# A change to a kernel

A Trainium2 kernel in raw Bass. Each change is traced through the code before it is run; then its result is given, and at the end why.

## The inputs

From the reference program:

~~~python
D_MODEL = 1024
BATCH = 1
SEQ = 512
DEPTH = 2
N_MIXERS = 2
HEAD_DIM = 64
N_Q_HEADS = D_MODEL // HEAD_DIM
N_KV_HEADS = N_Q_HEADS // 4
GROUP = N_Q_HEADS // N_KV_HEADS
ROT_DIM = HEAD_DIM // 4
ROPE_THETA = 500000.0
WINDOW = 128
BLOCK = 128
IDX_HEADS = 8
IDX_DIM = 64
IDX_ROT_DIM = IDX_DIM // 4
TOPK_MAX = 256
D_FF = 4 * D_MODEL
EPS = 1e-6
N_A = (DEPTH + 1) // 2
N_B = DEPTH // 2
QD = N_Q_HEADS * HEAD_DIM
KVD = N_KV_HEADS * HEAD_DIM
A_IN = QD + 2 * KVD
B_SPLITS = [QD, QD + KVD, QD + 2 * KVD, QD + 2 * KVD + IDX_HEADS * IDX_DIM,
            QD + 2 * KVD + IDX_HEADS * IDX_DIM + IDX_DIM]
B_IN = B_SPLITS[-1] + IDX_HEADS
kernel_name = "hybrid_swa_sink_dsa_trunk"
_drawn_inputs = setup_inputs
def setup_inputs(seed: int = 0) -> dict:
    key = jax.random.key(seed)
    ks = jax.random.split(key, 10)
    f32 = jnp.float32
    x = jax.random.normal(ks[0], (BATCH, SEQ, D_MODEL), f32)
    positions = jnp.broadcast_to(jnp.arange(SEQ, dtype=jnp.int32)[None, :], (BATCH, SEQ))
    norm_gains = 1.0 + 0.05 * jax.random.normal(ks[1], (DEPTH, 4, D_MODEL), f32)
    w_mlp_up = jax.random.normal(ks[2], (DEPTH, D_MODEL, D_FF), f32) * D_MODEL ** -0.5
    w_mlp_down = jax.random.normal(ks[3], (DEPTH, D_FF, D_MODEL), f32) * D_FF ** -0.5
    a_w_in = jax.random.normal(ks[4], (N_A, D_MODEL, A_IN), f32) * D_MODEL ** -0.5
    a_w_out = jax.random.normal(ks[5], (N_A, QD, D_MODEL), f32) * QD ** -0.5
    a_sinks = 0.5 * jax.random.normal(ks[6], (N_A, N_Q_HEADS), f32)
    b_w_in = jax.random.normal(ks[7], (N_B, D_MODEL, B_IN), f32) * D_MODEL ** -0.5
    b_w_out = jax.random.normal(ks[8], (N_B, QD, D_MODEL), f32) * QD ** -0.5
    return {"x": x, "positions": positions, "norm_gains": norm_gains,
            "w_mlp_up": w_mlp_up, "w_mlp_down": w_mlp_down,
            "a_w_in": a_w_in, "a_w_out": a_w_out, "a_sinks": a_sinks,
            "b_w_in": b_w_in, "b_w_out": b_w_out}
def setup_inputs(seed=0):
    import zlib
    import numpy as np
    out = dict(_drawn_inputs(seed))
    spreads = {}
    factors = {'a_sinks': 2.935}
    for name, (base, spread) in spreads.items():
        noise = np.random.default_rng([zlib.crc32(name.encode()), seed]).standard_normal(out[name].shape)
        drawn = base * np.exp(spread * noise) if base else spread * noise
        out[name] = __import__('jax').numpy.asarray(drawn.astype(out[name].dtype))
    for name, factor in factors.items():
        out[name] = (out[name] * factor).astype(out[name].dtype)
    return out
~~~

## The kernel

This version passes the check below. Parts that the changes do not touch are left out, as marked.

~~~python
import concourse.bass as bass
from concourse import mybir
from contextlib import ExitStack
P = 128
D, SEQ, DEPTH = 1024, 512, 2
NH, NKV, HD = 16, 4, 64
GROUP = NH // NKV
FF = 4 * D
IDX_HEADS, IDX_DIM = 8, 64
TOPK = min(256, SEQ // 4)
EPS = 1e-6
KT = D // P
# ... lines 13 to 19 left out
UNIT = 4 * 512
# ... lines 21 to 24 left out
IDX_COLS = 88
# ... lines 26 to 41 left out
AT = counts()
# ... lines 43 to 45 left out
STEPS = [(layer, i, g) for layer in range(2) for i in range(NB) for g in range(NKV)]
# ... lines 47 to 64 left out
def hybrid_trunk(nc, x, positions, gains, w_up, w_down, a_in, a_out, sinks, b_in, b_out, consts, out):
# ... lines 66 to 68 left out
    with ctx:
        def sb(name, shape, dt=f32):
            return ctx.enter_context(nc.sbuf_tensor(name, shape, dt))
        def sem(name):
            return ctx.enter_context(nc.semaphore(name))
        xT = sb("xT", [P, KT, SEQ])
        in_hi, in_lo = sb("in_hi", [P, KT, SEQ], f32r), sb("in_lo", [P, KT, SEQ], f32r)
# ... lines 76 to 90 left out
        ones = sb("ones", [P, P])
# ... lines 92 to 94 left out
        banks = [ctx.enter_context(nc.psum_tensor(f"bank{i}", [P, 512], f32)) for i in range(8)]
        ident, rot_t, inv_freq = const[:, 0:P], const[:, P:2 * P], const[:, 2 * P:2 * P + 1]
# ... lines 97 to 124 left out
        half_used = sem("half_used")
        tile_done, tile_out = sem("tile_done"), sem("tile_out")
        gains_t, gains_out = sem("gains_t"), sem("gains_out")
        x_t, x_ready = sem("x_t"), sem("x_ready")
        in_hi_done, in_lo_done = sem("in_hi_done"), sem("in_lo_done")
        sq_done, sq_added, sq_zero = sem("sq_done"), sem("sq_added"), sem("sq_zero")
        ssq_done, ms_done, rstd_done = sem("ssq_done"), sem("ms_done"), sem("rstd_done")
        diag_done, rb_done, rb_out = sem("diag_done"), sem("rb_done"), sem("rb_out")
# ... lines 133 to 154 left out
        NORM = {"in0": 0, "post0": 1, "mlp0": 2, "mlp_post0": 3, "qi": 4, "post1": 5, "mlp1": 6, "mlp_post1": 7}
# ... lines 156 to 163 left out
        def o_place(t, N):
            _, i, g = STEPS[N]
# ... lines 166 to 175 left out
        def _(sp):
            def load(u, src, it=0, d_it=0):
                slot = u % 2
                dst = w_raw[:, slot, :].rearrange("p (k n) -> p k n", k=4)
                if u >= 2:
                    sp.wait_ge(w_lo_done, it * d_it + (u - 1))
                for a in range(2):
                    sp.dma_start(dst[64 * a:64 * a + 64], src(a)).then_inc(w_in[slot], 16)
# ... lines 184 to 186 left out
            for j in range(NB):
                sp.dma_start(x_rows[:, j, :], x[j * P:(j + 1) * P, :]).then_inc(x_in, 16)
            def load_out(name, w):
                u0 = AT[name][0]
# ... lines 191 to 196 left out
            def load_mlp(layer):
                u0 = AT[f"mlp{layer}"][0]
                def quarter(q, it):
                    for j in range(MLP_UNITS):
                        g, h = (j % 4) // 2, j % 2
                        if j < 4:
                            rows, cols = slice(512 * h, 512 * h + 512), bass.ds(q * 1024 + 512 * g, 512)
                            w = w_up[layer]
                        else:
                            rows, cols = bass.ds(q * 1024 + 512 * h, 512), slice(512 * g, 512 * g + 512)
                            w = w_down[layer]
                        v = w[rows, cols].rearrange("(k p) n -> p k n", p=P)
                        load(u0 + j, lambda a: v[64 * a:64 * a + 64], it, MLP_UNITS)
# ... lines 210 to 221 left out
            sp.wait_ge(w_lo_done, u - 1)
            sp.dma_start(dst[:, :, 0:IDX_DIM], b_in[:, c0:c0 + IDX_DIM].rearrange("(k p) n -> p k n", p=P)).then_inc(w_in[u % 2], 16)
# ... lines 224 to 230 left out
            for half in range(2):
                for j in range(NB):
                    sp.wait_ge(out_v, half * NB + j + 1)
                    sp.dma_start(out[j * P:(j + 1) * P, half * 512:half * 512 + 512],
                                 out_rows[:, j, half * 512:half * 512 + 512]).then_inc(out_in, 16)
            sp.wait_ge(out_in, 16 * 2 * NB)
        @block.gpsimd
        def _(pool):
            nc.gpsimd.memset(band[:], 0.0).then_inc(setup_g, 1)
            nc.gpsimd.memset(ones[:], 1.0).then_inc(setup_g, 1)
# ... lines 241 to 245 left out
            def norm_sums(n):
                if n:
                    pool.wait_ge(ssq_done, n)
                if n == NORM["post1"]:
# ... lines 250 to 259 left out
            def rope_first(name, m):
                R = ROPE_AT[name] + m
                rows = IDX_COLS if name == "ki" else P
# ... lines 263 to 274 left out
            for layer in range(DEPTH):
                norm_sums(NORM[("in0", "qi")[layer]])
                pool.wait_ge(cs_done, 2 * layer + 2)
                if layer:
                    for m in range(4):
                        rope_first("qi", m)
                    for m in range(4):
                        rope_add("qi", m)
# ... lines 283 to 294 left out
                norm_sums(NORM[f"post{layer}"])
                norm_sums(NORM[f"mlp{layer}"])
                pool.wait_ge(upd, (2 * layer + 1) * KT)
                nc.gpsimd.memset(y, 0.0).then_inc(y_zero, 1)
                norm_sums(NORM[f"mlp_post{layer}"])
        @block.scalar
        def _(act):
# ... lines 302 to 308 left out
            def split(u, done, heads=False, cols=UNIT, it=0, d_it=0):
                slot = u % 2
                act.wait_ge(w_in[slot], it * (16 * d_it) + 32 * (u // 2 + 1))
                unit_free(u, done)
                if heads:
                    s = w_raw[:, slot, :].rearrange("p (k a r c) -> p k a r c", k=4, a=2, r=4)
                    d = w_hi[:, slot, :].rearrange("p (k r a c) -> p k r a c", k=4, a=2, r=4)
                    for a in range(2):
                        last = nc.scalar.activation(d[:, :, :, a, :], s[:, :, a, :, :], ACT.Copy)
                else:
                    last = nc.scalar.activation(w_hi[:, slot, 0:cols], w_raw[:, slot, 0:cols], ACT.Copy)
                last.then_inc(w_hi_done, 1)
            def feed(n, pre, layer, which, k):
                act.wait_ge(x_ready, n * KT + k + 1)
                nc.scalar.activation(in_hi[:, k, :], xT[:, k, :], ACT.Copy, scale=gain(layer, which, k)).then_inc(in_hi_done, 1)
            def square(norm, src, k):
                if k >= 2:
                    act.wait_ge(sq_added, norm * (KT - 1) + k - 1)
                elif norm:
                    act.wait_ge(ssq_done, norm)
                nc.scalar.activation(sq[:, k % 2, :], src, ACT.Square).then_inc(sq_done, 1)
            def rb_copy(pre, norm):
                act.wait_ge(rb_done, norm + 1)
                nc.scalar.activation(rb[:], banks[rb_bank(norm)][:], ACT.Copy).then_inc(rb_out, 1)
            def copy_raw(name, m):
# ... lines 334 to 337 left out
                rows = IDX_COLS if name == "ki" else P
                nc.scalar.activation(raw[0:rows, R % 4, :], banks[T % 8][0:rows, :], ACT.Copy).then_inc(raw_out, 1)
# ... lines 340 to 344 left out
            def hi_v(name, m):
                V = V_AT[name] + m
                act.wait_ge(vt_done, V + 1)
                bank = banks[(AT[name][1] + 10 + m) % 8]
                nc.scalar.activation(v_place(v_hi, m), bank[:].rearrange("p (j a c) -> p j a c", j=NB, a=2),
# ... lines 350 to 366 left out
            def pt_high(K):
# ... lines 368 to 370 left out
                nc.scalar.activation(pt_hi[:, K % PT_PLACES, :], banks[att_bank(K >= PT_AT[16], 4 + K % 2)][:], ACT.Copy).then_inc(pt_hi_done, 1)
            def o_high(N):
                act.wait_ge(pv_done, PT_AT[N + 1])
                nc.scalar.activation(o_place(in_hi, N), banks[att_bank(N >= 16, 6 + (N // 2) % 2)][:].rearrange("p (r n) -> p r n", r=GROUP),
                                     ACT.Copy).then_inc(o_hi_done, 1)
            def attention(layer):
                base = 16 * layer
                for j in range(19):
# ... lines 379 to 388 left out
                    for c in range(2):
                        for K in blocks_of(base, j - 1, c, c + 1):
                            pt_high(K)
                        if j < 16:
# ... lines 393 to 399 stand in the diff
                        for f in fs:
# ... lines 401 to 408 stand in the diff
                        sp(j)
                    if not (last and layer):
# ... lines 411 to 417 stand in the diff
                for k in range(KT):
                    act.wait_ge(tile_out, t0 + MLP_TILES * (QUARTERS - 1) + 8 + k + 1)
                    square(NORM[f"mlp_post{layer}"], y[:, k, :], k)
            def feed_all(name, n, layer, which):
# ... lines 422 to 431 stand in the diff
            nc.scalar.activation(cos_arg, ang, ACT.Abs).then_inc(trig, 1)
            act.wait_ge(trig, 2)
            nc.scalar.activation(cos[:], cos_arg, ACT.Sin, bias=half_pi, scale=-1.0).then_inc(trig, 1)
            for layer in range(DEPTH):
# ... lines 436 to 441 stand in the diff
                    uk, tk, _ = AT["ki"]
                    split(uq + 1, (tile_done, tq))
                    feed_all("qi", 2, 1, 0)
                    act.wait_ge(setup_v, SETUP_OPS + 1)
                    split(uk, (half_used, gq + 1), cols=KT * IDX_COLS)
                    rb_copy(2, NORM["qi"])
                    for m in range(4):
                        copy_raw("qi", m)
                    split(u0, (tile_done, tq + 4), heads=True)
                    split(u0 + 1, (tile_done, tk + 1), heads=True)
                    for m in range(4):
                        hi_rope("qi", m)
                    copy_raw("ki", 0)
                    hi_rope("ki", 0)
                    act.wait_ge(rope_hi, ROPE_AT["ki"] + 1)
                    act.wait_ge(rope_lo, ROPE_AT["ki"] + 1)
# ... lines 458 to 464 stand in the diff
                        hi_rope(name, m)
                    for m in (range(4 * g, 4 * g + 4) if g < 2 else (9,)):
                        copy_raw(name, m)
                    if g == 1 or not layer and g == 0:
                        split(u0 + 2 * g + 3, (tile_done, t0 + 4 * g + 4), heads=g < 1)
                    if layer and g == 0:
                        for X in range(8 * (NB - 1)):
                            if X == 8:
                                split(u0 + 3, (tile_done, t0 + 4), heads=True)
# ... lines 474 to 477 left out
                            nc.scalar.activation(relu[:, X % 2, 0:W], banks[idx_bank(X)][:, 0:W], ACT.Relu).then_inc(idx_relu, 1)
# ... lines 479 to 483 left out
                split(u0 + 7, (tile_done, t0 + 12))
                u0, t0, g0 = AT[f"out{layer}"]
                for g in range(OUT_GROUPS):
                    split(u0 + 2 * g + 2, (half_used, g0 + g + 1))
                    for k in range(4 * g, 4 * g + 4):
                        act.wait_ge(tile_out, t0 + k + 1)
# ... lines 490 to 496 stand in the diff
            def split(u, done, heads=False, cols=UNIT, it=0, d_it=0):
                slot = u % 2
                dve.wait_ge(w_hi_done, it * d_it + (u + 1))
                if heads:
                    s = w_raw[:, slot, :].rearrange("p (k a r c) -> p k a r c", k=4, a=2, r=4)
                    h = w_hi[:, slot, :].bitcast(f32).rearrange("p (k r a c) -> p k r a c", k=4, a=2, r=4)
                    d = w_lo[:, slot, :].rearrange("p (k r a c) -> p k r a c", k=4, a=2, r=4)
                    for a in range(2):
                        last = nc.vector.tensor_tensor(d[:, :, :, a, :], s[:, :, a, :, :], h[:, :, :, a, :], ALU.subtract)
                else:
                    last = nc.vector.tensor_tensor(w_lo[:, slot, 0:cols], w_raw[:, slot, 0:cols],
                                                   w_hi[:, slot, 0:cols].bitcast(f32), ALU.subtract)
                last.then_inc(w_lo_done, 1)
            def feed_lo(n, layer, which, k):
                dve.wait_ge(in_hi_done, n * KT + k + 1)
                nc.vector.scalar_tensor_tensor(out=in_lo[:, k, :], in0=xT[:, k, :], scalar=gain(layer, which, k),
                                               in1=in_hi[:, k, :].bitcast(f32), op0=ALU.mult,
                                               op1=ALU.subtract).then_inc(in_lo_done, 1)
            def stats(norm):
                dve.wait_ge(ssq_done, norm + 1)
                nc.vector.tensor_scalar(ms, banks[ssq_bank(norm)][:, 0:NB], 1.0 / D, EPS, ALU.mult, ALU.add).then_inc(ms_done, 1)
                dve.wait_ge(rstd_done, norm + 1)
                for j in range(NB):
                    nc.vector.tensor_scalar(diag[:, j, :], ident, rstd[:, j:j + 1], None, ALU.mult).then_inc(diag_done, 1)
            def update(norm, n, layer, which, nxt, u=None):
                dve.wait_ge(rb_done, norm + 1)
                for k in range(KT + 1):
                    if k < KT:
                        if k >= 2:
                            dve.wait_ge(x_ready, n * KT + k - 1)
                        nc.vector.scalar_tensor_tensor(out=tmp_a[:, k % 2, :], in0=y[:, k, :], scalar=gain(layer, which, k),
                                                       in1=banks[rb_bank(norm)][:], op0=ALU.mult, op1=ALU.mult).then_inc(upd, 1)
                    if k and nxt:
                        feed_lo(n, *nxt, k - 1)
                    if k == 4 and nxt:
                        split(u, None)
                    if k < KT:
                        dve.wait_ge(upd, (n - 1) * KT + k + 1)
                        nc.vector.tensor_tensor(xT[:, k, :], xT[:, k, :], tmp_a[:, k % 2, :], ALU.add).then_inc(x_ready, 1)
# ... lines 536 to 539 left out
            def rope_turned(name, m):
                T, R = AT[name][1] + m, ROPE_AT[name] + m
                rows = IDX_COLS if name == "ki" else P
# ... lines 543 to 545 left out
                nc.vector.tensor_tensor(turned[0:rows, R % 2, :], banks[T % 8][0:rows, :], sin_r[0:rows], ALU.mult).then_inc(tile_out, 1)
            def rope_add(name, m):
                R = ROPE_AT[name] + m
                rows = IDX_COLS if name == "ki" else P
# ... lines 550 to 558 left out
            def rope_tiles(name, ms, between):
                last = None
                for m in ms:
# ... lines 562 to 564 left out
                    if last is not None:
                        rope_low(name, last)
                    last = m
                rope_low(name, last)
            def masked(N, r):
# ... lines 570 to 582 left out
                nc.vector.tensor_tensor_reduce(out=probs[:, s, r, 0:W], in0=banks[att_bank(layer, r)][:, 0:W], in1=mask, scale=-SCALE,
# ... lines 584 to 606 left out
            def pt_low(K):
                dve.wait_ge(pt_hi_done, K + 1)
                nc.vector.tensor_tensor(pt_lo[:, K % PT_PLACES, :], banks[att_bank(K >= PT_AT[16], 4 + K % 2)][:], pt_hi[:, K % PT_PLACES, :].bitcast(f32),
                                        ALU.subtract).then_inc(pt_lo_done, 1)
            def o_low(N):
                pair = N // 2
                dve.wait_ge(o_hi_done, pair + 1)
                nc.vector.tensor_tensor(o_place(in_lo, N), banks[att_bank(N >= 16, 6 + pair % 2)][:].rearrange("p (r n) -> p r n", r=GROUP),
                                        o_place(in_hi, N).bitcast(f32), ALU.subtract).then_inc(o_lo_done, 1)
# ... lines 616 to 654 left out
            def index_scores(u):
                dve.wait_ge(wi_t, 1)
                nc.vector.tensor_scalar(wi[:], banks[AT["ki"][1] % 8][:, 0:NB * IDX_COLS].rearrange(
                    "p (j c) -> p j c", j=NB)[:, :, WI_AT:WI_AT + IDX_HEADS], IDX_SCALE, None, ALU.mult).then_inc(wi_out, 1)
                dve.wait_ge(wi_out, 1)
                for X in range(8 * (NB - 1)):
# ... lines 661 to 663 left out
                    if X == 8:
                        split(u, None, heads=True)
# ... lines 666 to 676 left out
                    nc.vector.tensor_tensor(v, v, own, ALU.add).then_inc(top_v, 1)
                top_n[0] += NB - 1
                top_wait()
# ... lines 680 to 686 stand in the diff
                        dve.wait_ge(act_hi_done, it * HID + (h0 + f + 1))
                        nc.vector.tensor_tensor(act_lo[:, f, :], tmp_b[:, f % 3, :], act_hi[:, f, :].bitcast(f32),
                                                ALU.subtract).then_inc(act_lo_done, 1)
                    def hidden(f):
                        dve.wait_ge(tile_done, it * MLP_TILES + (t0 + f + 1))
                        nc.vector.tensor_tensor(tmp_a[:, f % 2, :], banks[(t0 + f) % 8][:], rb[:], ALU.mult).then_inc(tile_out, 1)
                        dve.wait_ge(tile_out, it * MLP_TILES + (t0 + f + 1))
                        if not (isinstance(it, int) and it * HID + h0 + f < 3):
                            dve.wait_ge(act_lo_done, it * HID + (h0 + f - 2))
                        nc.vector.scalar_tensor_tensor(out=tmp_b[:, f % 3, :], in0=tmp_a[:, f % 2, :], scalar=0.0,
                                                       in1=tmp_a[:, f % 2, :], op0=ALU.max, op1=ALU.mult).then_inc(relu2, 1)
                    def down(k):
# ... lines 699 to 710 stand in the diff
                        if f % 4:
                            low(f - 1)
                    low(7)
                    sp(5)
                    sp(6)
                    dve.wait_ge(y_zero, layer + 1)
                    dve.wait_ge(tile_out, it * MLP_TILES + (t0 + 8))
                    for k in range(4):
                        down(k)
                    sp(7)
                    if not (last and layer):
                        sp(8)
                    for k in range(4, 8):
# ... lines 724 to 730 stand in the diff
            nc.vector.memset(half_neg, -0.5).then_inc(setup_v, 1)
            nc.vector.memset(small[:, 12:13], PI / 2).then_inc(setup_v, 1)
            nc.vector.memset(ceiling, -NEG).then_inc(setup_v, 1)
# ... lines 734 to 736 left out
            nc.vector.tensor_copy(gT[:], banks[7][:, 0:DEPTH * 4 * KT]).then_inc(gains_out, 1)
            dve.wait_ge(gains_out, 1)
            for k in range(KT + 1):
                if k < KT:
                    dve.wait_ge(x_t, k + 1)
                    nc.vector.tensor_copy(xT[:, k, :], banks[x_bank(k)][:]).then_inc(x_ready, 1)
                if k:
# ... lines 744 to 750 stand in the diff
            dve.wait_ge(small_in, 32)
            n = [0]
            def link(ins):
# ... lines 754 to 758 left out
            link(nc.vector.tensor_scalar(ang, ang, inv_freq, None, ALU.mult))
            link(nc.vector.tensor_scalar(turns, ang, 1.0 / (2 * PI), ROUND, ALU.mult, ALU.add))
            link(nc.vector.tensor_scalar(turns, turns, -ROUND, None, ALU.add))
# ... lines 762 to 772 stand in the diff
                else:
# ... lines 774 to 781 stand in the diff
                    split(u0 + 1, None, heads=True)
                    rope_tiles("qi", range(4), None)
                    rope_turned("ki", 0)
# ... lines 785 to 792 stand in the diff
                else:
                    split(u0 + 3, None, heads=True)
                split(u0 + 4, None)
                rope_tiles(name, range(4), between)
                split(u0 + 5, None)
                if layer:
                    for _ in range(5):
                        top_round((1, 2))
                split(u0 + 6, None)
                rope_tiles(name, range(4, 8), between)
                def scaled_v(m):
                    R = ROPE_AT[name] + 10 + m
                    dve.wait_ge(tile_done, t0 + 10 + m + 1)
                    dve.wait_ge(rope_lo, R - 4 + 1)
                    nc.vector.tensor_tensor(roped[:, R % 4, :], banks[(t0 + 10 + m) % 8][:], rb[:], ALU.mult).then_inc(v_scaled, 1)
# ... lines 808 to 815 left out
                for m in range(2):
                    dve.wait_ge(v_hi_done, V_AT[name] + m + 1)
                    nc.vector.tensor_tensor(v_place(v_lo, m), banks[(t0 + 10 + m) % 8][:].rearrange(
# ... lines 819 to 829 left out
                split(u0 + 7, None)
                u0, t0, g0 = AT[f"out{layer}"]
                for g in range(OUT_GROUPS):
                    split(u0 + 2 * g + 2, None)
                    for k in range(4 * g, 4 * g + 4):
                        dve.wait_ge(tile_done, t0 + k + 1)
                        nc.vector.tensor_copy(y[:, k, :], banks[(t0 + k) % 8][:]).then_inc(tile_out, 1)
                    if g == 0:
                        split(u0 + 3, None)
# ... lines 839 to 846 stand in the diff
                update(NORM[f"mlp_post{layer}"], 2 * layer + 2, layer, 3, (1, 0) if layer == 0 else None,
                       AT["qi"][0] + 1)
            for half in range(2):
                for j in range(NB):
                    dve.wait_ge(out_t, half * NB + j + 1)
                    nc.vector.tensor_copy(out_rows[:, j, half * 512:half * 512 + 512], banks[(AT["end"][1] + half * 4 + j) % 8][:]).then_inc(out_v, 1)
        @block.tensor
        def _(pe):
            def three(bank, whi, wlo, xhi, xlo, start, stop):
                nc.tensor.matmul(bank, whi, xhi, start=start, stop=False)
                nc.tensor.matmul(bank, wlo, xhi, start=False, stop=False)
                return nc.tensor.matmul(bank, whi, xlo, start=False, stop=stop)
            def unit(u, t0, h, xs, k_ready, it=0, d_u=0, d_t=0, fresh=False, before={}, after={}):
                slot = u % 2
                hi = w_hi[:, slot, :].rearrange("p (k n) -> p k n", k=4)
                lo = w_lo[:, slot, :].rearrange("p (k n) -> p k n", k=4)
                pe.wait_ge(w_lo_done, it * d_u + (u + 1))
                order = [(k, m) for k in range(4) for m in range(4)] if fresh else [(k, m) for m in range(4) for k in range(4)]
                seen = set()
                for n, (k, m) in enumerate(order):
                    kk = 4 * h + k
                    if k not in seen:
                        k_ready(kk)
                        seen.add(k)
                    if k == 0 and m in before:
                        before[m]()
                    if h == 0 and k == 0 and t0 + m >= 8:
                        pe.wait_ge(tile_out, it * d_t + (t0 + m - 7))
                    ins = three(banks[(t0 + m) % 8][:], hi[:, k, m * P:(m + 1) * P], lo[:, k, m * P:(m + 1) * P],
                                xs[0][:, kk, :], xs[1][:, kk, :], h == 0 and k == 0, h == 1 and k == 3)
                    if h == 0 and n == 15:
                        ins.then_inc(half_used, 1)
                    if h == 1 and k == 3:
                        ins.then_inc(tile_done, 1)
                    if k == 3 and m in after:
                        after[m]()
            def ssq(norm):
                pe.wait_ge(sq_added, (norm + 1) * (KT - 1))
                pe.wait_ge(sq_done, (norm + 1) * KT)
                for j in range(NB):
                    col = banks[ssq_bank(norm)][:, j:j + 1]
                    nc.tensor.matmul(col, sq_sum[:, j * P:(j + 1) * P], ones[:, 0:1], start=True, stop=False)
                    ins = nc.tensor.matmul(col, sq[:, (KT - 1) % 2, j * P:(j + 1) * P], ones[:, 0:1], start=False, stop=True)
                ins.then_inc(ssq_done, 1)
            def spread(norm):
                for j in range(NB):
# ... lines 893 to 898 stand in the diff
                T, R = AT[name][1] + m, ROPE_AT[name] + m
                rows = IDX_COLS if name == "ki" else P
                pe.wait_ge(raw_out, R + 1)
                nc.tensor.matmul(banks[T % 8][0:rows, :], rot_t[0:rows, 0:rows], raw[0:rows, R % 4, :], start=True, stop=True).then_inc(rot_done, 1)
            def scores(N):
# ... lines 904 to 910 left out
                for r in range(GROUP):
# ... lines 912 to 914 left out
                    ins = three(banks[att_bank(layer, r)][:, 0:W], act_hi[rows, t, qs], act_lo[rows, t, qs],
                                k_hi[rows, p, k0:k0 + W], k_lo[rows, p, k0:k0 + W], True, True)
                    ins.then_inc(s_ready, 1)
            def transposes(N, K):
# ... lines 919 to 928 left out
                for r in range(GROUP):
                    ins = nc.tensor.transpose(banks[att_bank(layer, 4 + K % 2)][:, r * P:(r + 1) * P], probs[:, N % 3, r, c * P:(c + 1) * P], ident)
                ins.then_inc(pt_ready, 1)
            def weighted(N, K):
# ... lines 933 to 937 left out
                first, last = g % 2 == 0 and kb == kbs[0], g % 2 == 1 and kb == kbs[-1]
                if N == 16 * layer:
                    pe.wait_ge(tile_out, AT[f"in{layer}"][1] + 12)
                if first and pair >= 2:
                    pe.wait_ge(o_lo_done, pair - 1)
                c = 2 * HD * g + (HD if g % 2 == 0 else 0)
                three(banks[att_bank(layer, 6 + pair % 2)][:], v_hi[:, kb, c:c + P], v_lo[:, kb, c:c + P],
                      pt_hi[:, K % PT_PLACES, :], pt_lo[:, K % PT_PLACES, :], first, last).then_inc(pv_done, 1)
# ... lines 946 to 958 left out
            def mlp(layer):
                u0, t0, g0 = AT[f"mlp{layer}"]
                h0 = layer * QUARTERS * HID
                n = 2 * layer + 1
                def quarter(it, first):
                    for g in range(2):
                        for h in range(2):
                            before, after = {}, {}
                            if first and (g, h) == (0, 1):
                                after = norm_steps(NORM[f"mlp{layer}"])
                            if first and (g, h) == (1, 0):
                                before = {2: lambda: pe.wait_ge(rb_out, n + 1)}
                            unit(u0 + 2 * g + h, t0 + 4 * g, h, (in_hi, in_lo),
                                 lambda k: pe.wait_ge(in_lo_done, n * KT + k + 1), it, MLP_UNITS, MLP_TILES,
                                 fresh=first and (g, h) == (0, 0), before=before, after=after)
                    for g in range(2):
                        for h in range(2):
                            unit(u0 + 4 + 2 * g + h, t0 + 8 + 4 * g, h, (act_hi, act_lo),
                                 lambda k: pe.wait_ge(act_lo_done, it * HID + (h0 + k + 1)), it, MLP_UNITS, MLP_TILES)
# ... lines 978 to 985 stand in the diff
            pe.wait_ge(gains_out, 1)
            for k in range(KT):
                if k >= 4:
                    pe.wait_ge(x_ready, k - 3)
                for j in range(NB):
                    ins = nc.tensor.transpose(banks[x_bank(k)][:, j * P:(j + 1) * P], x_rows[:, j, k * P:(k + 1) * P], ident)
                ins.then_inc(x_t, 1)
            pe.wait_ge(setup_g, 4)
            for layer in range(DEPTH):
                name = f"in{layer}"
                u0, t0, g0 = AT[name]
                n = 2 * layer
                fed = lambda k: pe.wait_ge(in_lo_done, n * KT + k + 1)
                if layer:
                    uq, tq, _ = AT["qi"]
                    uk, tk, _ = AT["ki"]
                    unit(uq, tq, 0, (in_hi, in_lo), fed, fresh=True)
                    unit(uq + 1, tq, 1, (in_hi, in_lo), fed, after=norm_steps(NORM["qi"]))
                    pe.wait_ge(w_lo_done, uk + 1)
                    pe.wait_ge(tile_out, tk - 7)
                    hi = w_hi[:, uk % 2, 0:KT * IDX_COLS].rearrange("p (k n) -> p k n", k=KT)
                    lo = w_lo[:, uk % 2, 0:KT * IDX_COLS].rearrange("p (k n) -> p k n", k=KT)
                    for k in range(KT):
                        ins = three(banks[tk % 8][0:IDX_COLS, :], hi[:, k, :], lo[:, k, :], in_hi[:, k, :], in_lo[:, k, :], k == 0, k == KT - 1)
                    ins.then_inc(tile_done, 1)
                    for m in range(4):
                        rotate("qi", m)
                for g in range(A_IN_GROUPS):
                    rb_read = {m: lambda: pe.wait_ge(rb_out, n + 1)
                               for m in ((1,) if layer and g == 0 else (2,) if not layer and g == 1 else ())}
                    unit(u0 + 2 * g, t0 + 4 * g, 0, (in_hi, in_lo), fed, fresh=not layer and g == 0, before=rb_read)
                    if g == 0 and layer:
                        rotate("ki", 0)
                    elif g:
                        for m in range(4 * g - 4, 4 * g):
                            rotate(name, m)
                    after = {}
                    if g == 0 and layer == 0:
                        after = norm_steps(NORM["in0"])
                    elif g == 2:
                        after = {2: lambda: rotate(name, 8), 3: lambda: rotate(name, 9)}
                    unit(u0 + 2 * g + 1, t0 + 4 * g, 1, (in_hi, in_lo), fed, after=after)
                    if g == 0 and layer:
                        R = ROPE_AT["ki"]
                        pe.wait_ge(rope_done, R + 1)
                        for j in range(NB):
                            ins = nc.tensor.transpose(banks[tk % 8][:, j * IDX_COLS:(j + 1) * IDX_COLS],
                                                      roped[0:IDX_COLS, R % 4, j * P:(j + 1) * P], ident[0:IDX_COLS, 0:IDX_COLS])
# ... lines 1034 to 1037 left out
                        for X in range(8 * (NB - 1)):
                            b, hd = X // 8 + 1, X % 8
                            rows = slice(64 * (hd % 2), 64 * (hd % 2) + 64)
                            if X < 4:
                                pe.wait_ge(tile_out, AT["qi"][1] + 5)
# ... lines 1043 to 1045 left out
                            three(banks[idx_bank(X)][:, 0:W], act_hi[rows, hd // 2, qs], act_lo[rows, hd // 2, qs],
                                  pt_hi[rows, 0, 0:W], pt_lo[rows, 0, 0:W], True, True).then_inc(idx_ready, 1)
                        pe.wait_ge(idx_relu, 8 * (NB - 1))
                for m in range(2):
                    R = ROPE_AT[name] + 10 + m
                    pe.wait_ge(v_scaled, V_AT[name] + m + 1)
                    for j in range(NB):
                        ins = nc.tensor.transpose(banks[(t0 + 10 + m) % 8][:, j * P:(j + 1) * P], roped[:, R % 4, j * P:(j + 1) * P], ident)
                    ins.then_inc(vt_done, 1)
                attention(layer)
                u0, t0, g0 = AT[f"out{layer}"]
                pe.wait_ge(o_lo_done, 8 * (layer + 1))
# ... lines 1058 to 1065 stand in the diff
                if k == 0:
                    pe.wait_ge(tile_out, AT["end"][1])
                if k == 4:
                    pe.wait_ge(x_ready, 5 * KT)
                for j in range(NB):
                    ins = nc.tensor.transpose(banks[(AT["end"][1] + (k // 4) * 4 + j) % 8][:, (k % 4) * P:(k % 4 + 1) * P], xT[:, k, j * P:(j + 1) * P], ident)
# ... lines 1072 to 1105 left out
~~~

## The check

Each version is built for the chip and then run in the instruction-level simulator with its race detector on. The run must end, and the outputs must be finite and agree with the reference within bounds. A version can fail by a data race, a semaphore race, a deadlock, NaN or inf, wrong values, a read of memory that it has not written, or a refusal by the build. The simulator fills memory that was never written with NaN and refuses most reads of bytes that still belong to an earlier tile.

## Change 1, to the kernel above

~~~diff
--- before.py
+++ after.py
@@ -393,7 +393,7 @@
                             expo(N, 2 + c)
             def mlp(layer):
                 u0, t0, g0 = AT[f"mlp{layer}"]
-                def quarter(it, last):
+                def quarter(it, last, first=False):
                     def sp(j):
                         split(u0 + j, mlp_used(it, j - 2, t0, g0), it=it, d_it=MLP_UNITS)
                     def hid(fs):
@@ -401,8 +401,11 @@
                             act.wait_ge(relu2, it * HID + (layer * QUARTERS * HID + f + 1))
                             nc.scalar.activation(act_hi[:, f, :], tmp_b[:, f % 3, :], ACT.Copy).then_inc(act_hi_done, 1)
                     sp(2)
-                    hid(range(0, 4))
+                    if first:
+                        rb_copy(2 * layer + 1, NORM[f"mlp{layer}"])
+                    hid(range(0, 2))
                     sp(3)
+                    hid(range(2, 4))
                     sp(4)
                     hid(range(4, 8))
                     for j in (5, 6, 7):
@@ -411,7 +414,7 @@
                         sp(8)
                     if not last:
                         sp(9)
-                quarter(0, False)
+                quarter(0, False, first=True)
                 with act.Fori(1, QUARTERS - 1) as it:
                     quarter(it, False)
                 quarter(QUARTERS - 1, True)
@@ -422,10 +425,14 @@
                 for k in range(KT):
                     feed(n, PRE[name], layer, which, k)
                     square(NORM[name], xT[:, k, :], k)
-            split(0, None, heads=True)
-            split(1, None, heads=True)
             act.wait_ge(gains_out, 1)
-            feed_all("in0", 0, 0, 0)
+            for k in range(KT):
+                feed(0, 0, 0, 0, k)
+                if k == 1:
+                    split(0, None, heads=True)
+                if k == 5:
+                    split(1, None, heads=True)
+                square(NORM["in0"], xT[:, k, :], k)
             act.wait_ge(setup_v, 2)
             act.wait_ge(trig_v, TRIG_OPS)
             nc.scalar.activation(sin[:], ang, ACT.Sin).then_inc(trig, 1)
@@ -436,6 +443,7 @@
                 name = f"in{layer}"
                 u0, t0, g0 = AT[name]
                 if layer == 0:
+                    split(u0 + 2, (half_used, g0 + 1), heads=True)
                     rb_copy(0, NORM["in0"])
                 else:
                     uq, tq, gq = AT["qi"]
@@ -458,7 +466,8 @@
                     act.dma_start(pt_hi[64:128, 0, :].bitcast(f32), pt_hi[0:64, 0, :].bitcast(f32)).then_inc(ki_dup, 16)
                     act.dma_start(pt_lo[64:128, 0, :].bitcast(f32), pt_lo[0:64, 0, :].bitcast(f32)).then_inc(ki_dup, 16)
                 for g in range(A_IN_GROUPS):
-                    split(u0 + 2 * g + 2, (half_used, g0 + g + 1), heads=g < 1)
+                    if g or layer:
+                        split(u0 + 2 * g + 2, (half_used, g0 + g + 1), heads=g < 1)
                     for m in range(4 * g - 4, 4 * g) if g else ():
                         if m == 7:
                             copy_raw(name, 8)
@@ -490,7 +499,6 @@
                         square(NORM[f"post{layer}"], y[:, k, :], k)
                     split(u0 + 2 * g + 3, (tile_done, t0 + 4 * g + 4))
                 feed_all(f"mlp{layer}", 2 * layer + 1, layer, 2)
-                rb_copy(2 * layer + 1, NORM[f"mlp{layer}"])
                 mlp(layer)
         @block.vector
         def _(dve):
@@ -680,7 +688,7 @@
             def mlp(layer):
                 u0, t0, g0 = AT[f"mlp{layer}"]
                 h0 = layer * QUARTERS * HID
-                def quarter(it, last):
+                def quarter(it, last, first=False):
                     def sp(j):
                         split(u0 + j, None, it=it, d_it=MLP_UNITS)
                     def low(f):
@@ -699,12 +707,16 @@
                         dve.wait_ge(tile_done, it * MLP_TILES + (t0 + 8 + k + 1))
                         nc.vector.tensor_tensor(y[:, k, :], y[:, k, :], banks[(t0 + k) % 8][:], ALU.add).then_inc(tile_out, 1)
                     sp(2)
+                    if first:
+                        stats(NORM[f"mlp{layer}"])
+                        dve.wait_ge(rb_out, 2 * layer + 2)
                     for f in range(4):
+                        if f == 3:
+                            sp(3)
                         hidden(f)
                         if f % 4:
                             low(f - 1)
                     low(3)
-                    sp(3)
                     sp(4)
                     for f in range(4, 8):
                         hidden(f)
@@ -724,7 +736,7 @@
                         down(k)
                     if not last:
                         sp(9)
-                quarter(0, False)
+                quarter(0, False, first=True)
                 with dve.Fori(1, QUARTERS - 1) as it:
                     quarter(it, False)
                 quarter(QUARTERS - 1, True)
@@ -744,7 +756,7 @@
                     if k == 1:
                         dve.wait_ge(x_ready, 1)
                     feed_lo(0, 0, 0, k - 1)
-                if k == 4:
+                if k == 3:
                     split(0, None, heads=True)
             split(1, None, heads=True)
             dve.wait_ge(const_in, 32)
@@ -762,11 +774,12 @@
             for c in TWO_PI_PARTS:
                 link(nc.vector.scalar_tensor_tensor(out=ang, in0=turns, scalar=-c, in1=ang, op0=ALU.mult, op1=ALU.add))
             link(nc.vector.tensor_scalar(ang, ang, PI_IN, -PI_IN, ALU.min, ALU.max))
-            stats(NORM["in0"])
             for layer in range(DEPTH):
                 name = f"in{layer}"
                 u0, t0, g0 = AT[name]
                 if layer == 0:
+                    split(u0 + 2, None, heads=True)
+                    stats(NORM["in0"])
                     dve.wait_ge(trig, 3)
                     dve.wait_ge(rb_out, 1)
                     scaled_tables(0)
@@ -774,8 +787,8 @@
                     uk = AT["ki"][0]
                     gap = w_raw[:, uk % 2, 0:KT * IDX_COLS].rearrange("p (k n) -> p k n", k=KT)[:, :, IDX_DIM:WI_AT]
                     nc.vector.memset(gap, 0.0).then_inc(setup_v, 1)
+                    split(uk, None, cols=KT * IDX_COLS)
                     stats(NORM["qi"])
-                    split(uk, None, cols=KT * IDX_COLS)
                     dve.wait_ge(rb_out, 3)
                     scaled_tables(1)
                     split(u0, None, heads=True)
@@ -785,8 +798,8 @@
                     rope_add("ki", 0)
                     rope_low("ki", 0)
                 between = (lambda: top_round((1, 2))) if layer else None
-                split(u0 + 2, None, heads=True)
                 if layer:
+                    split(u0 + 2, None, heads=True)
                     index_scores(u0 + 3)
                     for _ in range(4):
                         top_round((1, 2, 3))
@@ -839,8 +852,6 @@
                 dve.wait_ge(tile_out, t0 + 8)
                 stats(NORM[f"post{layer}"])
                 update(NORM[f"post{layer}"], 2 * layer + 1, layer, 1, (layer, 2), u0 + 5)
-                stats(NORM[f"mlp{layer}"])
-                dve.wait_ge(rb_out, 2 * layer + 2)
                 mlp(layer)
                 dve.wait_ge(tile_out, AT[f"mlp{layer}"][1] + 64)
                 stats(NORM[f"mlp_post{layer}"])
@@ -893,6 +904,15 @@
                     pe.wait_ge(diag_done, NB * norm + j + 1)
                     ins = nc.tensor.matmul(banks[rb_bank(norm)][:, j * P:(j + 1) * P], ones[:], diag[:, j, :], start=True, stop=True)
                 ins.then_inc(rb_done, 1)
+            def stay_warm(bank, n):
+                for _ in range(n):
+                    nc.tensor.matmul(bank, in_hi[:, 0, 0:P], in_hi[:, 0, :], start=True, stop=True)
+            def post_norm(norm, bank):
+                stay_warm(bank, 8)
+                ssq(norm)
+                stay_warm(bank, 9)
+                spread(norm)
+                stay_warm(bank, 14)
             def norm_steps(norm):
                 return {0: lambda: ssq(norm), 2: lambda: spread(norm)}
             def rotate(name, m):
@@ -978,8 +998,7 @@
                 quarter(0, True)
                 with pe.Fori(1, QUARTERS) as it:
                     quarter(it, False)
-                ssq(NORM[f"mlp_post{layer}"])
-                spread(NORM[f"mlp_post{layer}"])
+                post_norm(NORM[f"mlp_post{layer}"], banks[t0 % 8][:])
             pe.wait_ge(const_in, 32)
             nc.tensor.transpose(banks[7][:, 0:DEPTH * 4 * KT], g_rows[:], ident[0:DEPTH * 4 * KT, 0:DEPTH * 4 * KT]).then_inc(gains_t, 1)
             pe.wait_ge(x_in, 16 * NB)
@@ -1058,8 +1077,7 @@
                 for g in range(OUT_GROUPS):
                     for h in range(2):
                         unit(u0 + 2 * g + h, t0 + 4 * g, h, (in_hi, in_lo), lambda k: None)
-                ssq(NORM[f"post{layer}"])
-                spread(NORM[f"post{layer}"])
+                post_norm(NORM[f"post{layer}"], banks[t0 % 8][:])
                 mlp(layer)
             for k in range(KT):
                 pe.wait_ge(x_ready, 4 * KT + k + 1)
~~~

### Trace

1. The hunks in order.
- ACT `mlp.quarter`: gains `first`. `rb_copy` goes after `sp(2)`, and `hid(0..3)` is cut around `sp(3)` (`rb`, `act_hi`, `w_hi`).
- ACT start: `split(0)` and `split(1)` move inside the feeds (`w_hi`, `in_hi`, `sq`).
- ACT layer 0: `split(u0 + 2)` comes before `rb_copy(0)`, with the loop guard `if g or layer`. The old mlp `rb_copy` is removed.
- DVE `mlp.quarter`: `stats` and the `rb_out` wait go after `sp(2)`; `sp(3)` goes before `hidden(3)`.
- DVE start: `split(0)` at k == 3. `stats("in0")` follows `split(u0 + 2)`; `split(uk)` precedes `stats("qi")`; the layer-1 `split(u0 + 2)` keeps its place under `if layer`. The old mlp stats and wait are removed.
- PE: new `stay_warm` and `post_norm`. These matmuls read `in_hi[:, 0, :]` and write `banks[t0 % 8]`, with no increment. They replace the `ssq`/`spread` pairs after the out projection and after the MLP.

2. Startup: do ACT and DVE cross? ACT runs feed 0, square 0, feed 1, `split(0)`, square 1, feed 2. DVE at k=3 copies x tile 3, runs `feed_lo(2)` (which needs `in_hi_done` 3) and then `split(0)`, which needs `w_hi_done` 1. ACT has raised that right after feed 1. ACT's feed 2 needs `x_ready` 3, and DVE raises it at k=2. At k=5 ACT has fed six tiles and then runs `split(1)`; DVE asks for it only after its loop. Squares from k=2 wait on `sq_added`, which the pool raises from squares already issued. No cycle appears.

3. Layer 0 input: could DVE's `split(u0 + 2)` before `stats` starve PE? ACT's split waits for `half_used` at g0 + 1, raised by unit u0. That unit needs `w_lo_done` 1 and `in_lo_done` up to 4. PE reaches `spread` inside unit u0 + 1, where it waits for `diag_done`. By then unit u0 has finished, so ACT splits, DVE splits, and `stats` follows. The `trig_v` operations precede this on DVE. The order closes, and the guard leaves exactly one ACT split of this unit against one DVE split.

4. Layer 1 `qi`: ACT already runs `split(uk)` before `rb_copy(2)`. DVE now splits `uk` before stats; the ACT split requires `half_used` at gq + 1, from the first `qi` unit, which precedes `norm_steps`. The `gap` memset still comes before ACT's wait on `setup_v`. This is ordered.

5. First MLP quarter. DVE's `sp(2)` needs ACT's `sp(2)`; `mlp_used` is left out, but its argument is unit j−2, that is unit 0, which PE runs without needing `rb`. Then `stats` feeds `spread` in unit 1, ACT copies `rb`, and DVE passes `rb_out` 2·layer+2 before `hidden(0)`. At f=1 `low(0)` needs `act_hi_done` 1, and at f=2 `low(1)` needs 2; ACT's `hid(0..1)` gives both. At f=3 DVE needs ACT's `sp(3)`, issued right after `hid(0..1)`. Then `hidden(3)` waits for `act_lo_done` 1, from `low(0)`. ACT's `hid(2..3)` follows. A middle quarter runs the same order without the norm. No deadlock follows from the visible lines.

6. Moved `rb_copy`: does anyone still read `rb` or its bank? The write moves later, and its DVE readers `hidden` come after the `rb_out` wait. PE's wait `before={2: ...rb_out, n + 1}` in unit (1,0) needs only `sp(2)` first, which both engines issued before the norm. This closes.

7. First `stay_warm(bank, 8)` after the out projection writes bank t0 % 8. Is DVE's `tensor_copy(y[:, 0, :], banks[t0 % 8])` finished? The `tile_out` waits in the units with m=4..7 reach only t0−3..t0, so they do not cover tile t0. However, the last unit, u0 + 3, waits for `w_lo_done` at u0 + 4. DVE issues `split(u0 + 3)` after its g=0 copies k=0..3, and the Trainium skill (TensorE page) gives VectorE a strict FIFO. That wait orders the read before the write.

8. The same question for the MLP. Tile t0+8 of the last quarter lies in bank t0 % 8 and is read by `down(0)`. PE's last unit waits for the split of `sp(7)`, issued after `down(0..3)`. The bank is ordered. Whether `ssq_bank` or `rb_bank` shares this bank is decided by left-out lines and is set aside.

9. Operands: `in_hi` is f32r in SBUF, the stationary slice is [128,128], the moving slice is [128,512], and the output is one 2 KiB bank. `in_hi[:, 0, :]` was written by `o_high` or by an earlier feed. It is legal and written.

10. Now the read of `in_hi[:, 0, :]` over time. `post_norm` issues 8 matmuls, `ssq`, 9 matmuls, `spread`, then 14. `spread` ends with `ins.then_inc(rb_done, 1)`. The first 17 precede that increment on PE, and matmuls complete in program order. What orders the last 14 against the next writer?

11. Follow layer 0, norm `post0` = 1. DVE's `update` waits for `rb_done` 2, writes `tmp_a[:, 0, :]` and increments `upd`, adds into `xT[:, 0, :]`, and brings `x_ready` to 1·8+1 = 9. ACT's `feed(1, ..., k=0)` has one wait, `act.wait_ge(x_ready, n * KT + k + 1)` = 9, and then writes `in_hi[:, 0, :]`. This chain starts at `rb_done`, before the 14 matmuls. They carry no `then_inc`, and no wait in `update` or `feed` depends on a later PE event. PE reads `in_hi[:, 0, 0:P]` and `in_hi[:, 0, :]` while ACT may write the same bytes.

12. Does another wait hide it? ACT's preceding square on `y` depends on `tile_out`, which is older. In time, two DVE operations on 512 elements take roughly 1.3 µs by the skill's VectorE formula, while 14 matmuls with N=512 take about 14·215 ns = 3 µs even when warm at the bf16 rate. The write falls inside the reads.

13. Other trips: norm `mlp_post0` has the same tail, and `feed_all("qi", 2, 1, 0)` writes `in_hi[:, 0, :]` after `x_ready` 17; `post1` repeats it at `x_ready` 25. `mlp_post1` has no following feed. The values in bank t0 % 8 are overwritten by later groups that start with start=True, so the dummy results themselves do no harm.

14. Weighing: the reordered splits and norms close on each semaphore chain. The 14 trailing warm-up matmuls read `in_hi` slot 0 unordered with ACT's feed, on every schedule, first at `post0`. A reported data race is the expected first failure; altered values would matter little, as the real MLP matmuls follow on PE and wait for `in_lo_done`.

Verdict before the run: it fails with a data race (chance of passing: 4 in 100).

### Result

The version failed with a data race.

~~~text
RaceCondition: Single-core race (core 0)
WRITE(in_hi) without proper synchronization with prior op READ(in_hi) which is PE instruction #974, but this WRITE is only synchronized with PE instructions through #960.
Prior Instruction I-5659 :  PE Matmult out=[dt.float32@bank4_set:[[512, 128], [1, 512]]] in=[dt.float32r@in_hi_set:[[4096, 128], [1, 512]], dt.float32r@in_hi_set:[[4096, 128], [1, 128]]] start_tensor_calc=True stop_tensor_calc=True tile_size=(128, 128) tile_position=(0, 0) 
Current Instruction I-1234 : ACT Activation wait:S[x_ready]>=9 out=[dt.float32r@in_hi_set:[[4096, 128], [1, 512]]] in=[dt.float32@xT_set:[[4096, 128], [1, 512]], 0, dt.float32@gT_set+16:[[64, 128], [1, 1]], 0] func=ActivationFunctionType.Copy  update:S[in_hi_done]++1
~~~

## Trying a fix

Steps 10 and 11 found this. The message's PE #974 is the last of the 14 trailing `stay_warm` matmuls; ACT's feed holds only `x_ready` 9, which reaches PE through #960, the end of `spread`. The helper needs an operand that nobody rewrites: `ones`, written once before `setup_g` 4.

~~~diff
--- before.py
+++ after.py
@@ -907,5 +907,5 @@
             def stay_warm(bank, n):
                 for _ in range(n):
-                    nc.tensor.matmul(bank, in_hi[:, 0, 0:P], in_hi[:, 0, :], start=True, stop=True)
+                    nc.tensor.matmul(bank[:, 0:P], ones[:], ones[:], start=True, stop=True)
             def post_norm(norm, bank):
                 stay_warm(bank, 8)
~~~

`ones` is filled by the pool before PE passes `setup_g` 4, and no printed line writes it again, so all three `post_norm` bursts lose their conflict with the feeds. Output shrinks to 128 columns of the same bank, with no count changed. The remaining risk is a bank clash at `post1` or `mlp_post1`, resting on left-out `ssq_bank` and `rb_bank`, or a fault in the moved splits of later phases. Chance of passing: 85 in 100.

The patched version passed the check.

The pass confirms that no race on `in_hi` is left and that no clash of banks or splits followed; the patched version was not run on a chip. The patch cures the fault without added order. It gives up width: each filler matmul streams 128 columns in place of 512. "all three `post_norm` bursts lose their conflict" is too wide if it means the three `stay_warm` calls inside `post_norm`: only the 14 matmuls after `spread` conflicted, since `rb_done` covers the first 17.

## Why change 1 failed

The deciding rule, from the check's race detector and the code's semaphores, is that a write must be ordered after earlier reads of the same bytes, and an increment covers only what PE issued up to it. Before the change PE issued no read of `in_hi` between the `rb_done` increment and the feeds, so that increment covered every earlier reader.

On a chip the overlap could alter only the dummy products. `feed` still writes the right bytes, and the real matmuls wait for `in_lo_done` and start their groups with start=True, which overwrites the bank by the PSUM page. This race is therefore harmless to the results by the code; not run on a chip.

The trace in hindsight. The verdict was right. Steps 10 and 11 decided it, and both hold. Steps 2, 3 and 5 lean on left-out lines (`sq_added`, the `trig_v` operations, `mlp_used`), and step 8 set aside whether `ssq_bank` or `rb_bank` shares the bank. The patched version differs from the failing one in a single line that leaves the moved splits, the norms and the choice of bank as they were, so its pass bears out the closed chains and shows no clash on the bank that it still writes. Step 12's overlap time is an estimate, not run. Step 14's remark that altered values matter little agrees with the code.

To carry over. When filler matmuls are added after the instruction that carries the last increment, check who next writes each operand they read and whether any wait of that writer covers them; operands that nobody rewrites avoid the question.
